# A change to a kernel

A Trainium2 kernel in raw Bass. Each change is traced through the code before it is run; then its result is given, and at the end why.

## The inputs

From the reference program:

~~~python
D_MODEL = 1024
BATCH = 1
SEQ = 512
DEPTH = 1
GRID_W = 64
CTX_LEN = 256
N_MIXERS = 4
N_MOD = 6
EPS = 1e-6
FFN_HIDDEN = -(-8 * D_MODEL // (3 * 256)) * 256
GLA_HEADS = 4
GLA_QK = D_MODEL // 2
GLA_VD = D_MODEL
GLA_DK = GLA_QK // GLA_HEADS
GLA_DV = GLA_VD // GLA_HEADS
GLA_RANK = 16
GLA_GATE_NORM = 16.0
GLA_CHUNK = 64
GLA_IN = 2 * GLA_QK + GLA_VD + D_MODEL + 2 * GLA_RANK
HY_SHORT = 3
HY_BANDS = 16
HY_EMB = 1 + 2 * HY_BANDS
HY_FILTER_DIM = 64
HY_DECAY_TARGET = 1e-2
HY_FAST_DECAY = 0.3
HY_SLOW_DECAY = 1.5
ML_HEADS = 4
ML_INNER = 2 * D_MODEL
ML_DH = ML_INNER // ML_HEADS
ML_BLOCK = 4
ML_NBLOCKS = ML_INNER // ML_BLOCK
ML_CONV = 3
ML_CHUNK = 64
S5_GROUP = 16
S5_GROUPS = D_MODEL // S5_GROUP
S5_STATE = 64
S5_DT_MIN = 1e-3
S5_DT_MAX = 1e-1
N_GLA = (DEPTH + 3) // N_MIXERS
N_HY = (DEPTH + 2) // N_MIXERS
N_ML = (DEPTH + 1) // N_MIXERS
N_S5 = DEPTH // N_MIXERS
MIX_WIDTH = D_MODEL
POOL_WIDTH = MIX_WIDTH // 2
POOL_WINDOWS = (2, 4, 8, 16)
RET_HEADS = 4
def setup_inputs(seed=0):
    out = dict(first_inputs(seed))
    for name, value in second_inputs(seed + 1).items():
        if name != "x":
            out[name + "_2"] = value
    return out
def setup_inputs(seed=0):
    import zlib
    import numpy as np
    out = dict(_drawn_inputs(seed))
    spreads = {}
    factors = {'gla_norm_g': 5.065,
     'ffn1_norm_2': 3.046,
     'pool_scale_2': 2.761,
     'ret_norm_2': 4.333,
     'ffn2_norm_2': 3.824}
    for name, (base, spread) in spreads.items():
        noise = np.random.default_rng([zlib.crc32(name.encode()), seed]).standard_normal(out[name].shape)
        drawn = base * np.exp(spread * noise) if base else spread * noise
        out[name] = jnp.asarray(drawn.astype(out[name].dtype))
    for name, factor in factors.items():
        out[name] = (out[name] * factor).astype(out[name].dtype)
    return out
~~~

## The kernel

This version passes the check below. Parts that the changes do not touch are left out, as marked.

~~~python
from contextlib import ExitStack, contextmanager
import numpy as np
import concourse.bass as bass
from concourse import mybir
ALU = mybir.AluOpType
ACT = mybir.ActivationFunctionType
F32 = mybir.dt.float32
F32R = mybir.dt.float32r
U32 = mybir.dt.uint32
P = 128
D = 1024
T = 512
TC = 256
KD = D // P
F = 2816
KF = F // P
UC = 256
CPU = UC // P
# ... lines 19 to 24 left out
NCH = T // CHUNK
# ... lines 26 to 33 left out
for _name, _w in (("c", 2 * KD), ("mod_b", 6 * KD), ("norm_g", 4 * KD), ("b_gate", 2 * HG), ("gla_g", 2),
                  ("ffn1_g", KD), ("mix_g", KD), ("pool_scale", 4), ("ret_g", 4), ("ffn2_g", KD),
                  ("final_g", KD)):
    COLS[_name] = _n
    _n += _w
NCOLS = _n
GATE_ORDER = [d * HG + h for h in range(HG) for d in range(2)]
class Counts:
    def __init__(self, eng):
        self.eng, self.n, self.i, self.per = eng, {}, None, {}
    def expect(self, sem, more=1):
        self.n[sem] = self.n.get(sem, 0) + more
    def has(self, sem):
        return self.n.get(sem, 0) > 0
    def now(self, sem, back=0):
        value = self.n.get(sem, 0) - back
        assert value > 0, str(sem)
        if self.i is not None and self.per.get(sem, 0):
            value = self.i * self.per[sem] + value
        return value
    def next(self, sem, more=1):
        self.expect(sem, more)
        return self.now(sem)
    def upto(self, sem, value):
        self.n[sem] = max(value, self.n.get(sem, 0))
        return self.now(sem)
# ... lines 60 to 66 left out
        for sem, n in self.n.items():
# ... lines 68 to 71 left out
def build(nc, a):
    with ExitStack() as ctx:
        sems = {}
        def sem(name):
            if name not in sems:
                sems[name] = ctx.enter_context(nc.semaphore(name))
            return sems[name]
        top = [256]
        def place(name, shape, dtype=F32, at=None):
            size = int(np.prod(shape[1:])) * 4
            if at is None:
                at = top[0]
                top[0] += (size + 31) // 32 * 32
            assert at + size <= nc.sbuf_usable_end, (name, at, size)
            return nc.alloc_sbuf_tensor_at(name, shape, dtype, offset=at)
        def here(size):
            at = top[0]
            top[0] += size
            return at
        KB = 1024
        base = nc.sbuf_base
        top[0] = (base + 31) // 32 * 32
        w_raw = [place(f"w_raw{s}", [P, KD, UC]) for s in range(2)]
        w_hi = [place(f"w_hi{s}", [P, KD, UC], F32R) for s in range(2)]
        w_lo = [place(f"w_lo{s}", [P, KD, UC], F32R) for s in range(2)]
        mod_raw = place("mod_raw", [P, KD, P])
        xT = place("xT", [P, KD, T])
        act_at = here(32 * KB)
        a_hi = place("a_hi", [P, KD, T], F32R, act_at)
        a_lo = place("a_lo", [P, KD, T], F32R, act_at + 16 * KB)
        y_ffn = place("y_ffn", [P, KD, T], F32, act_at)
# ... lines 103 to 108 stand in the diff
        vc = [place(f"vc{s}", [P, 2, DV], F32, big + (12 + 2 * s) * KB) for s in range(2)]
        qT = place("qT", [P, HG, T], F32, big + 16 * KB)
        v = place("v", [P, PAIRS, D], F32, big + 24 * KB)
# ... lines 112 to 125 left out
        sr = place("sr", [P, KD, T], F32, big + 64 * KB)
# ... lines 127 to 143 left out
        tmp = [place(f"tmp{s}", [P, T]) for s in range(4)]
        col4 = place("col4", [P, 16])
        root4 = place("root4", [P, 16])
# ... lines 147 to 152 stand in the diff
        mod = place("mod", [P, 6 * KD, 2])
        gain = place("gain", [P, 5, KD])
        end16 = place("end16", [P, HG])
        sc = place("sc", [P, KD, 2])
        ident = place("ident", [P, P])
        ones = place("ones", [P, P])
        masks = place("masks", [P, 2, P])
        reset = place("reset", [P, T])
        one = place("one", [P, 1])
        bank = [ctx.enter_context(nc.psum_tensor(f"bank{b}", [P, T], F32)) for b in range(8)]
        ready = [sem(f"bank_ready{b}") for b in range(8)]
        free = [sem(f"bank_free{b}") for b in range(8)]
        raw_loaded = [sem(f"raw_loaded{s}") for s in range(2)]
# ... lines 166 to 171 stand in the diff
        mix_loaded, stored = sem("mix_constants_loaded"), sem("out_stored")
        const_set, silu_c_done, mods_done = sem("constants_set"), sem("silu_c_done"), sem("modulation_done")
        sq_streamed, sq_stream_used = sem("square_streamed"), sem("square_stream_used")
        var_done, root_done, diag_done = sem("mean_square_done"), sem("inverse_root_done"), sem("diagonal_done")
        y_squared, sum_step = sem("y_squared"), sem("square_sum_step")
        y_scaled, x_added = sem("y_scaled"), sem("x_added")
        scaled, norm_hi, norm_lo = sem("norm_scaled"), sem("norm_hi_done"), sem("norm_lo_done")
        silu_done, prod_done, gate_hi, gated = sem("silu_done"), sem("product_done"), sem("gated_hi_done"), sem("gated_done")
        chunk_done, sq_done = sem("chunk_done"), sem("chunk_squared")
        pair_done = [sem(f"column_pair_done{j}") for j in range(2)]
        rank_hi, rank_lo, glr_hi = sem("rank_hi_done"), sem("rank_lo_done"), sem("glr_hi_done")
        act_step, dve_step = sem("act_step"), sem("dve_step")
# ... lines 184 to 194 left out
        sums_ready, roots_ready = sem("square_sums_ready"), sem("roots_spread")
# ... lines 196 to 204 left out
        half_summed, out_done = sem("half_pair_summed"), sem("out_chunk_done")
        def col(name, j=0, n=1):
            return cols[:, COLS[name] + j:COLS[name] + j + n]
        def flat(t):
            return t[:].rearrange("p a b -> p (a b)")
# ... lines 210 to 217 left out
        def _(sp):
            cnt = Counts(sp)
            sp.dma_start(cols[:], a["cols"]).then_inc(cols_loaded, 16)
            sp.dma_start(xT[:], a["x_fm"]).then_inc(x_loaded, 16)
            sp.dma_start(cT[:], a["ctx_fm"]).then_inc(c_loaded, 16)
            sp.dma_start(ident[:], a["ident"]).then_inc(consts_loaded, 16)
            def load(s, src, width=UNIT):
                sp.wait_ge(hi_done[s], cnt.next(hi_done[s]))
                sp.wait_ge(lo_done[s], cnt.next(lo_done[s]))
                sp.dma_start(flat(w_raw[s])[:, 0:width], src).then_inc(raw_loaded[s], 16)
            def load_tile(j):
# ... lines 229 to 245 stand in the diff
                    m = n + 2
                    load(m % 2, a["gla_in"][m] if m < 12 else a["gla_out"][m - 12])
# ... lines 248 to 250 left out
            def ffn(w_in, w_out):
                both = {x[s]: 1 for x in (hi_done, lo_done) for s in range(2)}
                with cnt.loop(F // UC, both) as i:
                    for s in range(2):
                        load(s, w_in[bass.ds(i * 2 + s, 1)].rearrange("u p w -> p (u w)"))
                with cnt.loop(D // UC, {x: 2 for x in both}) as i:
                    for j, (k0, k1) in enumerate(OUT_PARTS):
                        src = w_out[bass.ds(i, 1), :, k0 * UC:k1 * UC].rearrange("u p w -> p (u w)")
                        load(j % 2, src, (k1 - k0) * UC)
            ffn(a["ffn0_in"], a["ffn0_out"])
            ffn(a["ffn1_in"], a["ffn1_out"])
            for n in range(10):
                load(n % 2, a["mix_in"][n])
                if n == 1:
                    sp.wait_ge(chunk_done, 2 * KD)
                    for dst, name in ((trig, "trig"), (decay, "decay"), (pool_w, "pool_w"), (pool_n, "pool_n")):
                        sp.dma_start(dst[:], a[name]).then_inc(mix_loaded, 16)
# ... lines 268 to 270 left out
            for m in range(KD):
                sp.wait_ge(out_done, m + 1)
                sp.dma_start(a["out"][:, m], y_ffn[:, m]).then_inc(stored, 16)
            sp.wait_ge(stored, 16 * KD)
# ... lines 275 to 284 left out
        def _(pe):
            cnt = Counts(pe)
            filled = [False] * 8
            def take(b):
                if filled[b]:
                    pe.wait_ge(free[b], cnt.next(free[b]))
                filled[b] = True
            def mm(out, lhs, rhs, first, last):
                return pe.matmul(out, lhs, rhs, start=first, stop=last, skip_group_check=True)
            def mm3(out, lhs, rhs, first, last):
                mm(out, lhs[0], rhs[0], first, False)
                mm(out, lhs[0], rhs[1], False, False)
# ... lines 297 to 303 stand in the diff
                order = [(k, c) for k in range(KD) for c in range(CPU)] if by_chunk else \
                        [(k, c) for c in range(CPU) for k in range(KD)]
                for k, c in order:
                    if by_chunk is norm_lo and c == 0:
                        pe.wait_ge(norm_lo, cnt.next(norm_lo))
                    if by_chunk is mixed_lo and c == 0 and k >= KD - HR:
                        pe.wait_ge(mixed_lo, cnt.upto(mixed_lo, k + 1))
# ... lines 311 to 316 stand in the diff
                return m
            def broadcast(b, n, diag):
                pe.wait_ge(diag_done, cnt.next(diag_done))
                mm(bank[b][:, 0:n], ones[:], diag[:, 0:n], True, True).then_inc(roots_ready, 1)
            def stats_streamed(b, n):
                for m in range(KD):
                    pe.wait_ge(sq_streamed, cnt.next(sq_streamed))
# ... lines 324 to 336 stand in the diff
            broadcast(6, T, tmp[3])
# ... lines 338 to 350 stand in the diff
                    pe.wait_ge(norm_lo, cnt.next(norm_lo))
                    m = mm3(bank[b][:, 0:n], (wr_hi[:, k], wr_lo[:, k]), (parts[0][:, k], parts[1][:, k]), k == 0, k == KD - 1)
                m.then_inc(glr_ready, 1)
# ... lines 354 to 360 stand in the diff
                        for k in range(KD):
# ... lines 362 to 368 stand in the diff
            pe.wait_ge(free[4], cnt.next(free[4]))
            filled[3] = filled[4] = False
            gla_unit(1, (3, 4), 5)
            pe.wait_ge(rank_lo, 3)
            def gates(i):
                g = GATE_ORDER[i]
                for part, c0, n in ((0, 0, T), (1, T, TC)):
                    x = 3 + 2 * part + i % 2
                    take(x)
                    filled[x] = False
# ... lines 379 to 382 left out
                    mm(bank[x][:, 0:n], wg[:, g * P:(g + 1) * P], glr[:, c0:c0 + n], True, True).then_inc(gates_ready, 1)
# ... lines 384 to 389 left out
            def context_keys(h):
                pe.wait_ge(ctx_key, cnt.next(ctx_key))
                pe.wait_ge(log_gate, cnt.upto(log_gate, 2 * (2 * h + 3) if h < 2 else 16))
                for j in range(4):
                    m = pe.transpose(bank[5][:, j * P:(j + 1) * P], dec_k[0][0][:, j * P:(j + 1) * P], ident[:])
                m.then_inc(ctx_keys_ready, 1)
            def v_unit(h):
                s = h % 2
                context_keys(h)
                if h < 2:
                    gates(4 + 2 * h)
# ... lines 401 to 406 stand in the diff
                            m = mm3(bank[b][:, j * DV:(j + 1) * DV],
# ... lines 408 to 414 stand in the diff
                filled[2] = False
                pe.wait_ge(log_gate, cnt.upto(log_gate, 12 if h == 0 else 16))
                take(6)
                for d in range(2):
                    for t in range(2):
                        m = mm(bank[6][:, d * DV:(d + 1) * DV], dec_k[0][1][:, (2 * d + t) * P:(2 * d + t + 1) * P],
                               vc[h % 2][:, t], t == 0, t == 1)
                m.then_inc(ctx_state_ready, 1)
# ... lines 423 to 430 stand in the diff
            def scores(n):
                qd, kd, ke = dec_k[n % 2]
# ... lines 433 to 439 left out
                for t in range(PAIRS):
                    m = mm(bank[4][:, t * P:(t + 1) * P], kd[:, t * P:(t + 1) * P], qd[:, t * P:(t + 1) * P], True, True)
                m.then_inc(scan_scores, 1)
            def scan(n):
                h, d, g = head_of(n)
                order = range(NCH) if d == 0 else range(NCH)[::-1]
# ... lines 446 to 492 left out
                scan(n)
            pe.wait_ge(o_summed, cnt.next(o_summed, HG))
            for h in range(HG):
                m = token_sums(4, PAIRS * h, tmp[h], T, True, True)
            m.then_inc(sums_ready, 1)
# ... lines 498 to 505 stand in the diff
                stats_streamed(5, T)
                broadcast(5, T, tmp[3])
            pe.wait_ge(sum_step, cnt.next(sum_step, KD))
            for b in range(4):
                take(b)
                filled[b] = False
            double_norm()
            def ffn(final=False):
                def group(by_chunk=None):
                    if cnt.has(silu_done):
                        pe.wait_ge(silu_done, cnt.now(silu_done))
                    unit(0, (0, 1), (a_hi, a_lo), by_chunk, silu_in)
                    cnt.expect(silu_done, CPU)
                    if cnt.has(gated):
                        pe.wait_ge(gated, cnt.now(gated))
                    unit(1, (2, 3), (a_hi, a_lo), None, up_ready)
                    cnt.expect(gated, CPU)
                    filled[0] = filled[1] = filled[2] = filled[3] = False
                def out_body():
                    for j in range(2):
                        pe.wait_ge(pair_done[j], cnt.now(pair_done[j]))
# ... lines 527 to 532 stand in the diff
                                    m = mm3(bank[b][:], weights(s, k - k0, c), (g_hi[:, k], g_lo[:, k]), k == 0, k == KF - 1)
                                if k1 == KF:
                                    m.then_inc(out_ready, 1)
                            if k1 < KF:
                                m.then_inc(unit_used[s], 1)
                        cnt.expect(pair_done[j])
# ... lines 539 to 545 stand in the diff
                    out_body()
                    out_body()
                else:
                    with cnt.loop(2, {lo_done[0]: 4, lo_done[1]: 4, pair_done[0]: 1, pair_done[1]: 1}):
                        out_body()
                pe.wait_ge(pair_done[1], cnt.now(pair_done[1]))
# ... lines 552 to 555 left out
            for n in range(6):
                banks = ((0, 1), (2, 3))[n % 2]
# ... lines 558 to 577 left out
            for g in range(4):
# ... lines 579 to 581 left out
                mm(bank[6][:], pool_w[:, g], pool_u[g][:], True, True).then_inc(pool_mapped, 1)
# ... lines 583 to 642 left out
            for n in range(4):
                for b in range(4):
                    filled[b] = False
                if n >= 2:
                    pe.wait_ge(pair_done[n % 2], cnt.upto(pair_done[n % 2], base[n % 2] + 1))
                unit(n % 2, ((0, 1), (2, 3))[n % 2], (m_hi, m_lo), mixed_lo if n == 0 else None, mix_out)
            for j in range(2):
                pe.wait_ge(pair_done[j], cnt.upto(pair_done[j], base[j] + 2))
# ... lines 651 to 656 left out
        def _(act):
            cnt = Counts(act)
            def split_hi(s):
                act.wait_ge(raw_loaded[s], cnt.next(raw_loaded[s], 16))
                nc.scalar.activation(flat(w_hi[s]), flat(w_raw[s]), ACT.Copy).then_inc(hi_done[s], 1)
            def stream_squares(src, n, summed=False):
                for m in range(KD):
# ... lines 664 to 667 left out
                    nc.scalar.activation(tmp[m % 2][:, 0:n], src[:, m], ACT.Square).then_inc(sq_streamed, 1)
                cnt.expect(sq_stream_used)
            def norm_his(dst, n, shift=None):
                for m in range(KD):
                    act.wait_ge(scaled, cnt.next(scaled))
                    if shift is None:
                        ins = nc.scalar.activation(dst[:, m], tmp[m % 2][:, 0:n], ACT.Copy)
                    else:
                        ins = nc.scalar.activation(dst[:, m], tmp[m % 2][:, 0:n], ACT.Identity, bias=shift(m))
# ... lines 677 to 685 left out
            act.wait_ge(cols_loaded, 16)
            nc.scalar.activation(flat(sc), col("c", 0, 2 * KD), ACT.Silu).then_inc(silu_c_done, 1)
# ... lines 688 to 695 stand in the diff
            norm_his(hc_hi, TC, lambda m: mod[:, m, 1:2])
            split_hi(1)
# ... lines 698 to 700 left out
            def gate_logs(i):
                g = GATE_ORDER[i]
                parts = [(part, tmp[2 * part + i % 2][:, 0:n]) for part, n in ((0, T), (1, TC))]
# ... lines 704 to 710 left out
                for part, t in parts:
                    act.wait_ge(abs_done, cnt.now(abs_done, 1 - part))
                    nc.scalar.activation(t, t, ACT.Exp, scale=-1.0).then_inc(act_step, 1)
                    cnt.expect(act_step)
                for part, t in parts:
                    act.wait_ge(act_step, cnt.now(act_step, 1 - part))
# ... lines 717 to 735 left out
            for h in range(HG):
# ... lines 737 to 745 left out
                nc.scalar.activation(dec_k[0][1][:], bank[5][:], ACT.Copy).then_inc(ctx_tok, 1)
# ... lines 747 to 792 left out
            for m in range(KD):
                act.wait_ge(scaled, cnt.next(scaled))
                nc.scalar.activation(a_hi[:, m], sr[:, m], ACT.Copy).then_inc(norm_hi, 1)
            for n in range(4):
                for c in range(CPU):
# ... lines 798 to 800 left out
                    if m >= 2:
                        act.wait_ge(sum_step, cnt.next(sum_step))
                    nc.scalar.activation(tmp[m % 2][:], bank[b][:], ACT.Square).then_inc(y_squared, 1)
# ... lines 804 to 810 left out
            def ffn(final=False):
                def group():
                    split_hi(1)
                    if cnt.has(gated):
                        act.wait_ge(gated, cnt.now(gated))
                    for c in range(CPU):
                        act.wait_ge(silu_in, cnt.next(silu_in))
                        nc.scalar.activation(tmp[c][:], bank[c][:], ACT.Silu).then_inc(silu_done, 1)
# ... lines 819 to 821 left out
                def out_body(final=False):
                    for j in range(2):
                        split_hi(1)
                        act.wait_ge(unit_used[0], cnt.next(unit_used[0]))
                        split_hi(0)
                        act.wait_ge(unit_used[1], cnt.next(unit_used[1]))
                        split_hi(1)
                        if not (final and j == 1):
                            act.wait_ge(unit_used[0], cnt.next(unit_used[0]))
# ... lines 831 to 833 left out
                with cnt.loop(F // UC - 1, {raw_loaded[0]: 16, raw_loaded[1]: 16, gated: CPU,
# ... lines 835 to 838 left out
                    out_body(True)
                else:
# ... lines 841 to 848 stand in the diff
            ffn()
            norm_his(a_hi, T)
# ... lines 851 to 858 left out
            for n in range(2):
                for b in (2 * n, 2 * n + 1):
                    t = 2 * (b % 2)
                    act.wait_ge(ready[b], cnt.next(ready[b]))
                    nc.scalar.activation(vr[:, t:t + 2, n * UC:(n + 1) * UC],
# ... lines 864 to 880 left out
            def mixed_upper(h):
                act.wait_ge(scaled, cnt.next(scaled))
# ... lines 883 to 901 left out
        def _(dve):
            cnt = Counts(dve)
            V = nc.vector
            def split_lo(s):
                dve.wait_ge(hi_done[s], cnt.next(hi_done[s]))
                V.tensor_tensor(flat(w_lo[s]), flat(w_raw[s]), flat(w_hi[s]).bitcast(F32), ALU.subtract).then_inc(lo_done[s], 1)
            def mean_square(b, n, width):
                dve.wait_ge(sums_ready, cnt.next(sums_ready))
                V.tensor_scalar(col4[:, 0:n], bank[b][:, 0:n], 1.0 / width, EPS, ALU.mult, ALU.add).then_inc(var_done, 1)
            def diagonal(dst, n, c0=0):
                V.tensor_tensor(dst[:, 0:n * P].rearrange("p (t q) -> p t q", q=P), spread(ident[:], 1, [P, n, P]),
                                spread(root4[:, c0:c0 + n], 2, [P, n, P]), ALU.mult).then_inc(diag_done, 1)
# ... lines 914 to 918 left out
            def norm_parts(src, b, gains, n, hi, lo, shift=None):
                def lower(m):
# ... lines 921 to 923 left out
                    if shift is None:
                        V.tensor_tensor(lo[:, m], t, up, ALU.subtract).then_inc(norm_lo, 1)
                        cnt.expect(norm_lo)
                    else:
                        V.scalar_tensor_tensor(lo[:, m], t, shift(m), up, ALU.add, ALU.subtract).then_inc(norm_lo, 1)
                        cnt.expect(norm_lo)
                for m in range(KD):
                    if m >= 2:
                        dve.wait_ge(norm_lo, cnt.now(norm_lo))
                    V.scalar_tensor_tensor(tmp[m % 2][:, 0:n], src[:, m], gains(m), bank[b][:, 0:n], ALU.mult, ALU.mult).then_inc(scaled, 1)
# ... lines 934 to 940 left out
            dve.wait_ge(consts_loaded, 16)
            mean_square(6, PAIRS, D)
            dve.wait_ge(root_done, cnt.next(root_done))
            diagonal(tmp[3], PAIRS)
            mean_square(5, 2, D)
            dve.wait_ge(root_done, cnt.next(root_done))
            diagonal(dec_k[0][2], 2)
            dve.wait_ge(roots_ready, cnt.next(roots_ready, 2))
            dve.wait_ge(rank_hi, cnt.next(rank_hi))
            V.tensor_tensor(flat(wr_lo), small_raw[:, 0], flat(wr_hi).bitcast(F32), ALU.subtract).then_inc(rank_lo, 1)
            dve.wait_ge(rank_hi, cnt.next(rank_hi))
# ... lines 952 to 959 stand in the diff
            for u in range(2):
                V.scalar_tensor_tensor(gain[:, u], mod[:, KD:2 * KD, u], 1.0, col("norm_g", 0, KD), ALU.add, ALU.mult).then_inc(mods_done, 1)
                cnt.expect(mods_done)
            dve.wait_ge(mods_done, cnt.now(mods_done))
            norm_parts(xT, 6, lambda m: gain[:, 0, m:m + 1], T, a_hi, a_lo, lambda m: mod[:, m, 0:1])
            dve.wait_ge(norm_lo, cnt.now(norm_lo))
# ... lines 966 to 975 left out
            V.tensor_copy(kcT[:, 0:2].rearrange("p a b -> p (a b)"), bank[2][:]).then_inc(free[2], 1)
            split_lo(0)
            dve.wait_ge(ready[5], cnt.next(ready[5]))
            V.tensor_copy(kcT[:, 2:4].rearrange("p a b -> p (a b)"), bank[5][:]).then_inc(free[5], 1)
            split_lo(1)
            dve.wait_ge(consts_loaded, 48)
            def log_gates(i):
                g = GATE_ORDER[i]
                parts = ((G, 0, T), (Gc, 1, TC))
                for dst, part, n in parts:
                    dve.wait_ge(abs_done, cnt.next(abs_done))
                    V.tensor_scalar(dst[:, g], bank[3 + 2 * part + i % 2][:, 0:n], col("b_gate", g), 0.0, ALU.add, ALU.min).then_inc(log_min, 1)
                    cnt.expect(log_min)
                for dst, part, n in parts:
                    dve.wait_ge(ln_done, cnt.next(ln_done))
                    dve.wait_ge(log_min, cnt.now(log_min, 1 - part))
                    V.tensor_tensor(dst[:, g], dst[:, g], tmp[2 * part + i % 2][:, 0:n], ALU.subtract).then_inc(log_gate, 1)
                    cnt.expect(log_gate)
                for dst, part, n in parts:
                    dve.wait_ge(log_gate, cnt.now(log_gate, 1 - part))
                    x = dst[:, g, ::-1] if part == 0 and g >= HG else dst[:, g]
                    keep = reset[:] if part == 0 else one[:, 0:1].to_broadcast([P, n])
                    V.tensor_tensor_scan(x, keep, x, 0.0, ALU.mult, ALU.add).then_inc(scanned, 1)
                    cnt.expect(scanned)
                if g < HG:
                    dve.wait_ge(scanned, cnt.now(scanned))
                    V.tensor_scalar(end16[:, g:g + 1], Gc[:, g, TC - 1:TC], 1.0 / GATE_NORM, None, ALU.mult).then_inc(ctx_end, 1)
# ... lines 1003 to 1008 left out
            for h in range(HG):
                dve.wait_ge(ctx_exp, cnt.next(ctx_exp, 2))
                V.memset(dec_k[0][0][:, TC:TC + 1], 1.0).then_inc(dve_step, 1)
                dve.wait_ge(dve_step, cnt.next(dve_step))
                e = dec_k[0][0][:].rearrange("p (d t) -> p d t", d=2)
                V.tensor_tensor(e, e, spread(kcT[:, h], 1, [P, 2, TC]), ALU.mult).then_inc(ctx_key, 1)
# ... lines 1015 to 1018 left out
                V.tensor_copy(flat(vc[h % 2]), bank[2][:]).then_inc(free[2], 1)
# ... lines 1020 to 1028 left out
            def decayed(n, j):
# ... lines 1030 to 1032 left out
                if j == 0:
                    V.tensor_tensor(ke[:], ke[:], kT[:, h], ALU.mult).then_inc(dec_done, 1)
# ... lines 1035 to 1046 left out
            for d in range(2):
                V.memset(flat(st[d]), 0.0).then_inc(dve_step, 1)
                dve.wait_ge(dve_step, cnt.next(dve_step))
# ... lines 1050 to 1055 left out
            dve.wait_ge(mod_used, cnt.next(mod_used, 3 * KD))
            V.tensor_tensor(mod[:, 2 * KD:5 * KD, 0], bank[7][:, 0:3 * KD], col("mod_b", 2 * KD, 3 * KD), ALU.add).then_inc(free[7], 1)
            cnt.expect(free[7])
            dve.wait_ge(free[7], cnt.now(free[7]))
            V.tensor_tensor(gain[:, 2], mod[:, 2 * KD:3 * KD, 0], col("norm_g", KD, KD), ALU.mult)
            V.scalar_tensor_tensor(gain[:, 3], mod[:, 4 * KD:5 * KD, 0], 1.0, col("norm_g", 2 * KD, KD), ALU.add, ALU.mult).then_inc(dve_step, 1)
            dve.wait_ge(dve_step, cnt.next(dve_step))
            dve.wait_ge(silu_r, cnt.next(silu_r))
            def scan(n):
                h, d, g = head_of(n)
                order = range(NCH) if d == 0 else range(NCH)[::-1]
# ... lines 1067 to 1069 left out
                for j in range(NCH - 1):
                    w = 7 * n + j
                    dve.wait_ge(kv_ready, cnt.next(kv_ready))
                    if j:
                        dve.wait_ge(state_done, cnt.now(state_done))
# ... lines 1075 to 1079 left out
                    V.scalar_tensor_tensor(state[w % 4][:], prev, ends[n % 2][:, c:c + 1], bank[6 + j % 2][:, 0:DV],
                                           ALU.mult, ALU.add).then_inc(state_done, 1)
# ... lines 1082 to 1093 left out
            for h in range(HG):
                diagonal(tmp[h], PAIRS, PAIRS * h)
            def lower_o(m):
                dve.wait_ge(norm_hi, cnt.next(norm_hi))
                V.tensor_tensor(a_lo[:, m], sr[:, m], a_hi[:, m].bitcast(F32), ALU.subtract).then_inc(norm_lo, 1)
                cnt.expect(norm_lo)
            for m in range(KD):
                if m % 2 == 0:
                    dve.wait_ge(roots_ready, cnt.next(roots_ready))
                V.tensor_tensor(sr[:, m], sr[:, m], bank[4 + m // 2][:], ALU.mult).then_inc(scaled, 1)
                cnt.expect(scaled)
# ... lines 1105 to 1118 stand in the diff
            dve.wait_ge(mod_used, cnt.next(mod_used, KD))
            V.tensor_tensor(mod[:, 5 * KD:, 0], bank[7][:, 3 * KD:4 * KD], col("mod_b", 5 * KD, KD), ALU.add).then_inc(dve_step, 1)
            dve.wait_ge(dve_step, cnt.next(dve_step))
            V.tensor_tensor(gain[:, 4], mod[:, 5 * KD:, 0], col("norm_g", 3 * KD, KD), ALU.mult).then_inc(dve_step, 1)
            dve.wait_ge(dve_step, cnt.next(dve_step))
            def double_norm(y, c, gains, shift=None):
                stats(6, tmp[3])
                for m in range(KD + 1):
                    if m < KD:
                        V.scalar_tensor_tensor(y[:, m], y[:, m], gain[:, c, m:m + 1], bank[6][:], ALU.mult, ALU.mult).then_inc(y_scaled, 1)
                        cnt.expect(y_scaled)
                    if m:
                        dve.wait_ge(y_scaled, cnt.now(y_scaled, 1 if m < KD else 0))
                        V.tensor_tensor(xT[:, m - 1], xT[:, m - 1], y[:, m - 1], ALU.add).then_inc(x_added, 1)
                stats(5, tmp[3])
                norm_parts(xT, 5, gains, T, a_hi, a_lo, shift)
            def sum_pair(banks, chunks, half, to_x, j):
                dst = xT if to_x else y_ffn
                for c in range(CPU):
# ... lines 1138 to 1141 left out
                    at = dst[:, chunks[c]]
                    if len(at.shape) == 3:
                        at = at.rearrange("p o t -> p (o t)")
                    b = bank[banks[c]][:]
                    if not to_x:
                        ins = V.tensor_scalar(at, b, 1.0, None, ALU.mult)
                    else:
                        ins = V.scalar_tensor_tensor(at, b, 0.5 if half else 1.0, at, ALU.mult, ALU.add)
                    ins.then_inc(chunk_done, 1)
                    cnt.expect(chunk_done)
                dve.wait_ge(pair_done[1 - j], cnt.now(pair_done[1 - j]))
                for c in range(CPU):
                    at = dst[:, chunks[c]]
                    if len(at.shape) == 3:
                        at = at.rearrange("p o t -> p (o t)")
                    dve.wait_ge(chunk_done, cnt.now(chunk_done, 1 - c))
                    V.tensor_tensor(tmp[c][:], at, at, ALU.mult).then_inc(sq_done, 1)
                    cnt.expect(sq_done)
                for c in range(CPU):
# ... lines 1161 to 1167 stand in the diff
                    split_lo(1)
                    split_lo(0)
                    for c in range(CPU):
                        dve.wait_ge(silu_done, cnt.next(silu_done))
                        dve.wait_ge(up_ready, cnt.next(up_ready))
                        if cnt.has(gated):
                            dve.wait_ge(gated, cnt.now(gated, 1 - c))
                        V.tensor_tensor(tmp[2 + c][:], tmp[c][:], bank[2 + c][:], ALU.mult).then_inc(prod_done, 1)
                        cnt.expect(prod_done)
                        V.tensor_tensor(hidden(g_hi, m0, c), tmp[c][:], bank[2 + c][:], ALU.mult).then_inc(gate_hi, 1)
                        cnt.expect(gate_hi)
                    for c in range(CPU):
                        dve.wait_ge(prod_done, cnt.now(prod_done, 1 - c))
                        dve.wait_ge(gate_hi, cnt.now(gate_hi, 1 - c))
                        V.tensor_tensor(hidden(g_lo, m0, c), tmp[2 + c][:], hidden(g_hi, m0, c).bitcast(F32), ALU.subtract).then_inc(gated, 1)
                        cnt.expect(gated)
# ... lines 1184 to 1190 left out
                        chunks = [bass.ds(i * 4 + (2 * j + c), 1) if not isinstance(i, int) else 4 * i + 2 * j + c for c in range(CPU)]
                        sum_pair((4 + 2 * j, 5 + 2 * j), chunks, True, to_x, j)
                def hidden(t, m0, c):
# ... lines 1194 to 1207 stand in the diff
                else:
                    with cnt.loop(2, {hi_done[0]: 4, hi_done[1]: 4, out_ready: 2 * CPU, chunk_done: 2 * CPU,
                                      sq_done: 2 * CPU, half_summed: 2, pair_done[0]: 1, pair_done[1]: 1}) as i:
# ... lines 1211 to 1215 left out
            stats(6, tmp[3])
            norm_parts(xT, 6, lambda m: col("mix_g", m), T, a_hi, a_lo)
            split_lo(1)
            dve.wait_ge(mix_loaded, 64)
            def pooling(g):
# ... lines 1221 to 1224 left out
                while s < w:
                    nxt = tmp[2 + turn]
                    V.tensor_copy(nxt[:, 0:s], cur[:, 0:s])
                    V.tensor_tensor(nxt[:, s:T], cur[:, s:T], cur[:, 0:T - s], ALU.add).then_inc(dve_step, 1)
                    dve.wait_ge(dve_step, cnt.next(dve_step))
                    cur, s, turn = nxt, 2 * s, 1 - turn
                V.tensor_tensor(cur[:, 0:16], cur[:, 0:16], pool_n[:, g], ALU.mult).then_inc(dve_step, 1)
                dve.wait_ge(dve_step, cnt.next(dve_step))
                V.scalar_tensor_tensor(u[:], cur[:], 1.0 / w, u[:], ALU.mult, ALU.subtract).then_inc(pooled, 1)
                cnt.expect(pooled)
                dve.wait_ge(pooled, cnt.now(pooled))
            def rotate(n):
                dst = kr if n < 4 else qr
                for c in range(CPU):
# ... lines 1239 to 1242 left out
                    if cnt.has(roped):
                        dve.wait_ge(roped, cnt.now(roped, 1 if c == 0 else 0))
                    V.tensor_tensor(t[0:64, :], b[64:128, :], trig[64:128, 1], ALU.mult)
                    V.tensor_tensor(t[64:128, :], b[0:64, :], trig[0:64, 1], ALU.mult)
                    V.tensor_tensor(dst[:, h], b[:], trig[:, 0], ALU.mult).then_inc(dve_step, 1)
                    dve.wait_ge(dve_step, cnt.next(dve_step))
                    V.tensor_tensor(dst[:, h], dst[:, h], t[:], ALU.add).then_inc(roped, 1)
# ... lines 1250 to 1270 left out
            def ret_decayed_scores(h):
                dve.wait_ge(ret_scored, cnt.next(ret_scored))
                V.tensor_tensor(ret_p[h % 2][:].rearrange("p (t q) -> p t q", q=P), bank[4][:].rearrange("p (t q) -> p t q", q=P),
                                spread(decay[:, 2, h], 1, [P, RCH, P]), ALU.mult).then_inc(ret_scores, 1)
            def ret_state(h):
# ... lines 1276 to 1278 left out
                V.tensor_scalar(r[:, 0], bank[7][:, 0:P], 1.0, None, ALU.mult).then_inc(r_state, 1)
                cnt.expect(r_state)
                for t in (1, 2):
                    dve.wait_ge(r_state, cnt.now(r_state))
                    V.scalar_tensor_tensor(r[:, t], r[:, t - 1], whole, bank[7][:, t * P:(t + 1) * P], ALU.mult, ALU.add).then_inc(r_state, 1)
                    cnt.expect(r_state)
            def ret_gated(h):
# ... lines 1286 to 1289 left out
                V.scalar_tensor_tensor(gr[:, h], bank[h % 2][:], col("ret_g", h), gr[:, h], ALU.mult, ALU.mult).then_inc(ret_o, 1)
                cnt.expect(ret_o)
            def ret_norm(h):
# ... lines 1293 to 1296 left out
                dve.wait_ge(ret_o, cnt.now(ret_o))
                V.tensor_tensor(gr[:, h], gr[:, h], bank[6][:], ALU.mult).then_inc(scaled, 1)
# ... lines 1299 to 1301 left out
            for g in range(4):
                dve.wait_ge(mixed_hi, cnt.next(mixed_hi))
                V.scalar_tensor_tensor(m_lo[:, g], bank[6][:], col("pool_scale", g), m_hi[:, g].bitcast(F32),
                                       ALU.mult, ALU.subtract).then_inc(mixed_lo, 1)
# ... lines 1306 to 1318 left out
            for h in range(1, HR):
# ... lines 1320 to 1322 left out
                ret_norm(h - 1)
                ret_gated(h)
# ... lines 1325 to 1331 stand in the diff
                if n < 3:
                    split_lo(n % 2)
            stats(6, tmp[3])
            norm_parts(xT, 6, lambda m: col("ffn2_g", m), T, a_hi, a_lo)
            ffn(True, final=True)
            stats(6, tmp[3])
            for m in range(KD):
                V.scalar_tensor_tensor(y_ffn[:, m], xT[:, m], col("final_g", m), bank[6][:], ALU.mult, ALU.mult).then_inc(out_done, 1)
def _units(w):
    n = w.shape[1] // UC
    return w.reshape(KD, P, n, UC).transpose(2, 1, 0, 3).reshape(n, P, UNIT)
# ... lines 1343 to 1351 left out
def _constants():
# ... lines 1353 to 1355 left out
    masks = np.stack([same & (j <= i), same & (j >= i)], 1).astype(f)
    reset = np.ones((P, T), f)
# ... lines 1358 to 1403 left out
        "mod01": _units(mod[:, :2 * D]), "mod25": _tiles(mod[:, 2 * D:]),
# ... lines 1405 to 1427 left out
~~~

## The check

Each version is built for the chip and then run in the instruction-level simulator with its race detector on. The run must end, and the outputs must be finite and agree with the reference within bounds. A version can fail by a data race, a semaphore race, a deadlock, NaN or inf, wrong values, a read of memory that it has not written, or a refusal by the build. The simulator fills memory that was never written with NaN and refuses most reads of bytes that still belong to an earlier tile.

## Change 1, to the kernel above

~~~diff
--- before.py
+++ after.py
@@ -103,6 +103,8 @@
         big = here(88 * KB)
         g_hi = place("g_hi", [P, KF, T], F32R, big)
         g_lo = place("g_lo", [P, KF, T], F32R, big + 44 * KB)
+        mod_w = [place(f"mod_w{n}", [P, KD, UC], F32, at) for n, at in
+                 enumerate([act_at + 8 * KB * n for n in range(4)] + [big + n * KB for n in (8, 16, 40, 56)])]
         kT = place("kT", [P, HG, T], F32, big)
         cT = place("cT", [P, KD, TC], F32, big)
         kcT = place("kcT", [P, HG, TC], F32, big + 8 * KB)
@@ -147,6 +149,7 @@
         power = place("power", [P, 16])
         dec_k = [[place(f"{x}0", [P, T]) for x in ("qd", "kd", "ke")],
                  [place(f"{x}1", [P, T], F32, big + (8 + 2 * j) * KB) for j, x in enumerate(("qd", "kd", "ke"))]]
+        sq_sum = dec_k[0][0]
         ret_q, ret_k, ret_p = ([tmp[j], dec_k[0][i]] for i, j in enumerate((0, 1, 3)))
         ends = [place(f"ends{s}", [P, NCH]) for s in range(2)]
         cols = place("cols", [P, NCOLS])
@@ -166,6 +169,8 @@
         hi_done = [sem(f"weight_hi_done{s}") for s in range(2)]
         lo_done = [sem(f"weight_lo_done{s}") for s in range(2)]
         unit_used = [sem(f"unit_used{s}") for s in range(2)]
+        mod_w_loaded = [sem(f"mod_weights_loaded{n}") for n in range(8)]
+        mod_w_used = sem("mod_weights_used")
         mod_loaded, mod_used = sem("mod_tile_loaded"), sem("mod_tile_used")
         cols_loaded, x_loaded, c_loaded = sem("cols_loaded"), sem("x_loaded"), sem("context_loaded")
         rank_loaded, consts_loaded = sem("rank_weights_loaded"), sem("constants_loaded")
@@ -229,17 +234,14 @@
                 if j:
                     sp.wait_ge(mod_used, cnt.next(mod_used))
                 sp.dma_start(flat(mod_raw), a["mod25"][j]).then_inc(mod_loaded, 16)
-            for n in range(10):
-                s = n % 2
-                if n >= 2:
-                    sp.wait_ge(unit_used[s], cnt.next(unit_used[s]))
-                src = a["mod01"][n] if n < 8 else a["gla_in"][n - 8]
-                sp.dma_start(flat(w_raw[s]), src).then_inc(raw_loaded[s], 16)
+            for n in range(8):
+                sp.dma_start(flat(mod_w[n]), a["mod01"][n]).then_inc(mod_w_loaded[n], 16)
                 if n == 3:
                     sp.dma_start(small_raw[:], a["rank_w"]).then_inc(rank_loaded, 16)
-                if n == 5:
-                    sp.dma_start(masks[:], a["masks"]).then_inc(consts_loaded, 16)
-                    sp.dma_start(reset[:], a["reset"]).then_inc(consts_loaded, 16)
+            for n in range(2):
+                sp.dma_start(flat(w_raw[n]), a["gla_in"][n]).then_inc(raw_loaded[n], 16)
+            sp.dma_start(masks[:], a["masks"]).then_inc(consts_loaded, 16)
+            sp.dma_start(reset[:], a["reset"]).then_inc(consts_loaded, 16)
             load_tile(0)
             for n in range(16):
                 if n + 2 < 16:
@@ -297,7 +299,12 @@
                 return mm(out, lhs[1], rhs[0], False, last)
             def weights(s, k, c):
                 return w_hi[s][:, k, c * P:(c + 1) * P], w_lo[s][:, k, c * P:(c + 1) * P]
-            def unit(s, banks, acts, by_chunk=None, says=None):
+            def mod_tile(j):
+                pe.wait_ge(mod_loaded, cnt.next(mod_loaded, 16))
+                for k in range(KD):
+                    m = mm(bank[7][:, j:j + 1], mod_raw[:, k], sc[:, k, 0:1], k == 0, k == KD - 1)
+                m.then_inc(mod_used, 1)
+            def unit(s, banks, acts, by_chunk=None, says=None, tile=None):
                 pe.wait_ge(lo_done[s], cnt.next(lo_done[s]))
                 for b in banks:
                     take(b)
@@ -311,6 +318,8 @@
                     m = mm3(bank[banks[c]][:], weights(s, k, c), (acts[0][:, k], acts[1][:, k]), k == 0, k == KD - 1)
                     if k == KD - 1:
                         m.then_inc(says or ready[banks[c]], 1)
+                    if tile is not None and order.index((k, c)) == KD - 1:
+                        mod_tile(tile)
             def token_sums(b, col0, src, n, first, last):
                 for j in range(n // P):
                     m = mm(bank[b][:, col0 + j:col0 + j + 1], src[:, j * P:(j + 1) * P], ones[:, 0:1], first and j == 0, last)
@@ -324,13 +333,8 @@
                     ins = token_sums(b, 0, tmp[m % 2], n, m == 0, m == KD - 1)
                     ins.then_inc(sq_stream_used if m < KD - 1 else sums_ready, 1)
             def stats_summed(b):
-                token_sums(b, 0, tmp[2], T, True, True).then_inc(sums_ready, 1)
+                token_sums(b, 0, sq_sum, T, True, True).then_inc(sums_ready, 1)
                 broadcast(b, T, tmp[3])
-            def mod_tile(j):
-                pe.wait_ge(mod_loaded, cnt.next(mod_loaded, 16))
-                for k in range(KD):
-                    m = mm(bank[7][:, j:j + 1], mod_raw[:, k], sc[:, k, 0:1], k == 0, k == KD - 1)
-                m.then_inc(mod_used, 1)
             pe.wait_ge(const_set, 3)
             stats_streamed(6, T)
             stats_streamed(5, TC)
@@ -338,13 +342,12 @@
             broadcast(5, TC, dec_k[0][2])
             pe.wait_ge(silu_c_done, 1)
             for n in range(8):
-                s = n % 2
-                pe.wait_ge(raw_loaded[s], cnt.next(raw_loaded[s], 16))
+                pe.wait_ge(mod_w_loaded[n], 16)
                 for c in range(CPU):
                     j = CPU * n + c
                     for k in range(KD):
-                        m = mm(bank[7][:, 2 * j:2 * j + 2], w_raw[s][:, k, c * P:(c + 1) * P], sc[:, k], k == 0, k == KD - 1)
-                m.then_inc(unit_used[s], 1)
+                        m = mm(bank[7][:, 2 * j:2 * j + 2], mod_w[n][:, k, c * P:(c + 1) * P], sc[:, k], k == 0, k == KD - 1)
+            m.then_inc(mod_w_used, 1)
             pe.wait_ge(rank_lo, 1)
             for b, n, parts in ((3, T, (a_hi, a_lo)), (4, TC, (hc_hi, hc_lo))):
                 for k in range(KD):
@@ -354,7 +357,7 @@
             filled[3] = filled[4] = True
             def gla_unit(n, banks, cx):
                 s = n % 2
-                unit(s, banks, (a_hi, a_lo))
+                unit(s, banks, (a_hi, a_lo), tile=2 * n)
                 if cx is not None:
                     take(cx)
                     for c in range(CPU):
@@ -362,7 +365,6 @@
                             m = mm3(bank[cx][:, c * TC:(c + 1) * TC], weights(s, k, c), (hc_hi[:, k], hc_lo[:, k]),
                                     k == 0, k == KD - 1)
                     m.then_inc(ready[cx], 1)
-                mod_tile(2 * n)
                 mod_tile(2 * n + 1)
             gla_unit(0, (0, 1), 2)
             pe.wait_ge(free[3], cnt.next(free[3]))
@@ -401,6 +403,8 @@
                     gates(5 + 2 * h)
                 pe.wait_ge(lo_done[s], cnt.next(lo_done[s]))
                 for b, tiles, parts in ((0, (0, 1), (a_hi, a_lo)), (1, (2, 3), (a_hi, a_lo)), (2, (0, 1), (hc_hi, hc_lo))):
+                    if b == 1:
+                        mod_tile(8 + 2 * h)
                     take(b)
                     for j, t in enumerate(tiles):
                         for k in range(KD):
@@ -408,7 +412,6 @@
                                     (parts[0][:, k, t * P:(t + 1) * P], parts[1][:, k, t * P:(t + 1) * P]),
                                     (w_hi[s][:, k], w_lo[s][:, k]), k == 0, k == KD - 1)
                     m.then_inc(ready[b], 1)
-                mod_tile(8 + 2 * h)
                 mod_tile(9 + 2 * h)
                 pe.wait_ge(ctx_tok, cnt.upto(ctx_tok, h + 1))
                 take(2)
@@ -423,8 +426,7 @@
             for h in range(HG):
                 v_unit(h)
             for n in range(4):
-                unit(n % 2, ((0, 1), (3, 4))[n % 2], (a_hi, a_lo))
-                mod_tile(16 + 2 * n)
+                unit(n % 2, ((0, 1), (3, 4))[n % 2], (a_hi, a_lo), tile=16 + 2 * n)
                 mod_tile(17 + 2 * n)
             filled[7] = True
             filled[3] = filled[4] = False
@@ -498,8 +500,7 @@
             for h in range(HG):
                 broadcast(4 + h, T, tmp[h])
             for n in range(4):
-                unit(n % 2, ((0, 1), (2, 3))[n % 2], (a_hi, a_lo), norm_lo if n == 0 else None)
-                mod_tile(24 + 2 * n)
+                unit(n % 2, ((0, 1), (2, 3))[n % 2], (a_hi, a_lo), norm_lo if n == 0 else None, tile=24 + 2 * n)
                 mod_tile(25 + 2 * n)
             def double_norm():
                 stats_summed(6)
@@ -527,6 +528,8 @@
                         for q, (k0, k1) in enumerate(OUT_PARTS):
                             s = q % 2
                             pe.wait_ge(lo_done[s], cnt.next(lo_done[s]))
+                            if k1 == KF:
+                                pe.wait_ge(gated, cnt.now(gated))
                             for c in range(CPU):
                                 b = 4 + 2 * j + c
                                 for k in range(k0, k1):
@@ -539,7 +542,7 @@
                 group(norm_lo)
                 with cnt.loop(F // UC - 1, {lo_done[0]: 1, lo_done[1]: 1, silu_done: CPU, gated: CPU}):
                     group()
-                pe.wait_ge(gated, cnt.now(gated))
+                pe.wait_ge(gated, cnt.now(gated, CPU))
                 for j in range(2):
                     cnt.expect(pair_done[j])
                 if final:
@@ -688,8 +691,6 @@
             act.wait_ge(rank_loaded, 16)
             nc.scalar.activation(flat(wr_hi), small_raw[:, 0], ACT.Copy).then_inc(rank_hi, 1)
             nc.scalar.activation(wg_hi[:], small_raw[:, 1], ACT.Copy).then_inc(rank_hi, 1)
-            for s in range(2):
-                cnt.expect(raw_loaded[s], 4 * 16)
             act.wait_ge(mods_done, cnt.next(mods_done))
             norm_his(a_hi, T, lambda m: mod[:, m, 0:1])
             split_hi(0)
@@ -841,8 +842,6 @@
                     with cnt.loop(2, {raw_loaded[0]: 64, raw_loaded[1]: 64, unit_used[0]: 4, unit_used[1]: 2,
                                       out_ready: 2 * CPU}):
                         out_body()
-            cnt.expect(unit_used[0], 4)
-            cnt.expect(unit_used[1], 4)
             double_norm_act(lambda m: mod[:, 3 * KD + m, 0:1])
             ffn()
             double_norm_act(None)
@@ -952,8 +951,7 @@
             V.tensor_copy(wg[0:64, :], wg_hi[0:64, :].bitcast(F32)).then_inc(rank_lo, 1)
             V.tensor_tensor(wg[64:128, :], small_raw[64:128, 1], wg_hi[64:128, :].bitcast(F32), ALU.subtract).then_inc(rank_lo, 1)
             dve.wait_ge(cols_loaded, 16)
-            dve.wait_ge(unit_used[0], cnt.next(unit_used[0], 4))
-            dve.wait_ge(unit_used[1], cnt.next(unit_used[1], 4))
+            dve.wait_ge(mod_w_used, 1)
             V.tensor_tensor(mod[:, 0:2 * KD], bank[7][:, 0:4 * KD].rearrange("p (j v) -> p j v", v=2),
                             spread(col("mod_b", 0, 2 * KD), 2, [P, 2 * KD, 2]), ALU.add).then_inc(dve_step, 1)
             dve.wait_ge(dve_step, cnt.next(dve_step))
@@ -1105,14 +1103,14 @@
                 if m:
                     lower_o(m - 1)
             lower_o(KD - 1)
-            V.memset(tmp[2][:], 0.0).then_inc(dve_step, 1)
+            V.memset(sq_sum[:], 0.0).then_inc(dve_step, 1)
             dve.wait_ge(dve_step, cnt.next(dve_step))
             for n in range(4):
                 for c in range(CPU):
                     dve.wait_ge(y_squared, cnt.next(y_squared))
                     if cnt.has(sum_step):
                         dve.wait_ge(sum_step, cnt.now(sum_step))
-                    V.tensor_tensor(tmp[2][:], tmp[2][:], tmp[c][:], ALU.add).then_inc(sum_step, 1)
+                    V.tensor_tensor(sq_sum[:], sq_sum[:], tmp[c][:], ALU.add).then_inc(sum_step, 1)
                     cnt.expect(sum_step)
                 if n < 3:
                     split_lo(n % 2)
@@ -1161,7 +1159,7 @@
                     dve.wait_ge(sq_done, cnt.now(sq_done, 1 - c))
                     if c:
                         dve.wait_ge(half_summed, cnt.now(half_summed))
-                    V.tensor_tensor(tmp[2][:], tmp[2][:], tmp[c][:], ALU.add).then_inc(pair_done[j] if c else half_summed, 1)
+                    V.tensor_tensor(sq_sum[:], sq_sum[:], tmp[c][:], ALU.add).then_inc(pair_done[j] if c else half_summed, 1)
                     cnt.expect(pair_done[j] if c else half_summed)
             def ffn(to_x, final=False):
                 def group(m0):
@@ -1194,14 +1192,14 @@
                     if isinstance(m0, int):
                         return t[:, m0 + c]
                     return t[:, bass.ds(m0 * CPU + (CPU + c), 1)].rearrange("p o t -> p (o t)")
+                for j in range(2):
+                    V.memset(sq_sum[:, j * (T // 2):(j + 1) * (T // 2)], 0.0).then_inc(pair_done[j], 1)
+                    cnt.expect(pair_done[j])
                 group(0)
                 with cnt.loop(F // UC - 1, {hi_done[0]: 1, hi_done[1]: 1, up_ready: CPU, silu_done: CPU,
                                             prod_done: CPU, gate_hi: CPU, gated: CPU}) as i:
                     group(i)
                 dve.wait_ge(gated, cnt.now(gated))
-                for j in range(2):
-                    V.memset(tmp[2][:, j * (T // 2):(j + 1) * (T // 2)], 0.0).then_inc(pair_done[j], 1)
-                    cnt.expect(pair_done[j])
                 if final:
                     out_body(0)
                     out_body(1, True)
@@ -1325,7 +1323,7 @@
                 if h + 1 < HR:
                     ret_state(h + 1)
             ret_norm(HR - 1)
-            V.memset(tmp[2][:], 0.0).then_inc(dve_step, 1)
+            V.memset(sq_sum[:], 0.0).then_inc(dve_step, 1)
             dve.wait_ge(dve_step, cnt.next(dve_step))
             for n in range(4):
                 sum_pair((2 * (n % 2), 2 * (n % 2) + 1), (CPU * n, CPU * n + 1), False, True, n % 2)
~~~

### Trace

1. Hunks, in order.
 - Placement: eight `mod_w` buffers of 8·256·4 = 8 KiB, four over `a_hi`/`a_lo`, four at big+8, +16, +40 and +56 KiB.
 - `sq_sum = dec_k[0][0]` names an existing buffer.
 - New semaphores `mod_w_loaded[0..7]` and `mod_w_used`.
 - SP: eight modulation loads into `mod_w` without waits; `w_raw` gets gla_in 0 and 1 at once; masks and reset follow.
 - PE: `mod_tile` is defined earlier; `unit` gains `tile`, run after order index 7; it writes bank 7.
 - PE: `stats_summed` reads `sq_sum`; the modulation loop reads `mod_w` and no longer increments `unit_used`.
 - PE: `gla_unit`, `v_unit`, the four following units and the four gla_out units move their even tile earlier.
 - PE ffn: the wait on `gated` is relaxed by CPU, and a full wait is added before the last part.
 - ACT: the `expect` calls on `raw_loaded` (64) and `unit_used` (4) go.
 - DVE: the `unit_used` waits become `mod_w_used`; the running sum moves from `tmp[2]` to `sq_sum`; the ffn memsets move before `group(0)`.

2. Do the `mod_w` buffers meet live bytes? `a_hi`/`a_lo` are first written by `norm_his` and `norm_parts` after `mods_done`. DVE reaches these after `dve.wait_ge(mod_w_used, 1)`, attached to the last modulation matmul. The Trainium skill's TensorE page says matmuls complete in program order, so this covers all eight buffers. `cT` occupies big+0..8 KiB and `mod_w4` starts at big+8 KiB. `kcT`, `qT` and `vc` are written later. The placements on lines 112 to 125 are left out, so +40 and +56 cannot be tested against all names there.

3. Do the counts still agree? `w_raw[s]` now receives its first `raw_loaded` increment from gla_in, and ACT's first `split_hi(s)` waits for 16 with the 64 removed. SP's next `load` waits for `hi_done` 1 and `lo_done` 1, the first split. For `unit_used`, PE drops four increments per slot, and ACT and DVE drop four each. In the looped `out_body`, ACT waits twice on slot 0 and once on slot 1 per j. The loop's 4 and 2 per two j agree. The counts close.

4. Bank 7 in the modulation phase: columns 0..31 are copied by DVE into `mod`, which reaches `mods_done` before the norm. `gla_unit(0)` needs the normed `a_hi` and `a_lo`, so tile 0 at order index 7 comes after that copy. The columns are each complete before the next `start`, so the shared zero region does no harm there.

5. Could the earlier tiles deadlock? Unit n with no `by_chunk` has order index 7 = (k 7, c 0). Tile 0 is loaded before the SP loop. The printed `load_tile` waits for the previous `mod_used`; the exact interleaving with `load` is on omitted lines. An earlier consumption of an even tile adds no need for a signal from later in its own unit, as far as the printed lines show. The `m` inside `mod_tile` is local, so the unit's `then_inc` goes where it did.

6. Units 8 to 11 take tiles 16..23, still before `filled[7] = True` and the scans. DVE then copies columns 0..23 and raises `free[7]`. The scan's later writes to bank 7 are ordered by that.

7. Gla_out units: tiles 24, 26, 28 and 30 now run inside `unit`. What else uses bank 7 there? Just before, PE runs `for h in range(HG): broadcast(4 + h, T, tmp[h])`, so h = 3 fills `bank[7][:, 0:512]`. DVE reads it in `V.tensor_tensor(sr[:, m], sr[:, m], bank[4 + m // 2][:], ALU.mult)` for m = 6 and m = 7, over all 512 columns.

8. When does PE write tile 24? For n = 0, `by_chunk` is `norm_lo`, so `order` runs k outermost: (0,0), (0,1), (1,0), (1,1), (2,0), (2,1), (3,0), (3,1). Index KD-1 = 7 is (3,1). PE waits once per k at c == 0, so only four of this phase's `norm_lo` increments have been required. The next instruction group is `mod_tile(24)`: it waits for `mod_loaded` and writes `bank[7][:, 24:25]` with `start` on k = 0.

9. Where is DVE after four `norm_lo`? `if m: lower_o(m - 1)` issues `lower_o(3)` in trip m = 4, after `sr[:, 4]` was multiplied from bank 6. Trips m = 5 (bank 6), 6 (bank 7) and 7 (bank 7) follow. The fourth `norm_lo` thus says nothing of the two reads of bank 7.

10. Does another wait order them? `unit` takes `banks` (0, 1), not 7. `mod_loaded` for tile 24 comes from SP, whose printed gate is `mod_used`, and has no term for DVE's multiply. The `broadcast` waits on `diag_done` come before the reads. `norm_hi` and `scaled` are not waited for by PE inside this unit. In the reverse direction, DVE waits for `mod_used` total 3·KD before the scans and KD more only after this loop, so it does not hold its reads until the tile is written. Nothing joins the two accesses.

11. The earlier order was `unit(...)` followed by `mod_tile(24)`. That unit required the wait at k = 7, hence `lower_o(7)`, which follows the m = 7 multiply. The move took that protection away. Effects on the chip: column 24 of the broadcast inverse root is replaced by a modulation value before m = 6 or 7 may read it. In addition the PSUM page of the Trainium skill states that a TensorE write and a VectorE access in one bank and quadrant at the same time raise `PSUM_COLLISION`. Tiles 25 to 31 come after (7, 1) of the first unit and are ordered.

12. `sq_sum` in the gla_out phase: `dec_k[0][0]` was last a scan operand, and PE's reads precede the `roots_ready` signals DVE waited for before its memset. In the mixing phase it is `ret_q[1]`, last read by PE for h = 3, whose result bank DVE consumed in `ret_gated(3)` before the memset. It closes.

13. The ffn memset before `group(0)`: products use `tmp[2]` and `tmp[3]`, now disjoint from `sq_sum`. PE's previous read of `sq_sum` raised `sums_ready`, which the preceding `stats` on DVE uses. DVE's bank 5 reads in `norm_parts` precede the memsets that raise `pair_done`.

14. The relaxed `gated` wait: 11 groups of 2 chunks; total minus 2 covers chunks 0..19. Chunks 20 and 21 are read in the part with `k1 == KF`, behind the full wait, provided `OUT_PARTS` (left out) puts both in its last part. The value is constant inside `cnt.loop(2, ...)` because `gated` is not among its keys. DVE's last `split_lo(0)` precedes its products, so PE's first part causes no cycle.

15. Ranking: the unordered bank 7 pair of `mod_tile(24)` against the m = 6 and m = 7 multiplies is missing on every schedule, whichever access comes first. Wrong values would only be its consequence. The other places close or depend on left-out placements. The forecast is a race report in the gla_out stage.

Verdict before the run: it fails with a data race (chance of passing: 4 in 100).

### Result

The version failed with a semaphore race.

~~~text
SemaphoreRace: DVE (I-6755) waits for semaphore $139 constants_loaded >= 16, which can be met by SP (I-162) (incremented it to 16) and also by SP (I-175) (incremented it to 48): on hardware the wait may pass after either.
~~~

## Trying a fix

The message says that DVE's wait for constants_loaded >= 16, taken before `mean_square(6, PAIRS, D)`, is met by the `ident` load (I-162, 16) or by I-175 (48), the last of `masks` and `reset`. The change set this off: those two loads stood at n == 5, behind `unit_used` waits that PE met only after DVE's `diag_done`, hence after DVE's wait. Now SP issues them with no wait. They must follow DVE's wait again. `mod_w_used` has one increment, after every modulation matmul, and restores all the old order; a split semaphore might miss a left-out wait for 48. The same slip, an event hoisted past the wait that ordered it, is in steps 8 to 11: `mod_tile(24)` ran after four `norm_lo` instead of eight, before DVE's bank 7 reads were ordered.

~~~diff
--- before.py
+++ after.py
@@ -241,4 +241,5 @@
             for n in range(2):
                 sp.dma_start(flat(w_raw[n]), a["gla_in"][n]).then_inc(raw_loaded[n], 16)
+            sp.wait_ge(mod_w_used, 1)
             sp.dma_start(masks[:], a["masks"]).then_inc(consts_loaded, 16)
             sp.dma_start(reset[:], a["reset"]).then_inc(consts_loaded, 16)
@@ -501,5 +502,7 @@
                 broadcast(4 + h, T, tmp[h])
             for n in range(4):
-                unit(n % 2, ((0, 1), (2, 3))[n % 2], (a_hi, a_lo), norm_lo if n == 0 else None, tile=24 + 2 * n)
+                unit(n % 2, ((0, 1), (2, 3))[n % 2], (a_hi, a_lo), norm_lo if n == 0 else None, tile=24 + 2 * n if n else None)
+                if n == 0:
+                    mod_tile(24)
                 mod_tile(25 + 2 * n)
             def double_norm():
~~~

The two loads now follow DVE's wait through `diag_done`, PE's broadcast and `mod_w_used`. Everything PE needs for that signal is issued by SP earlier, so no cycle appears, and no count changes. Tile 24 again follows all eight `norm_lo`, after the bank 7 reads, while the other even tiles stay early. The main risk is a further hidden fault: a `mod_w` placement against left-out names, or the relaxed `gated` wait against `OUT_PARTS`. Chance of passing: 77 in 100.

The patched version passed the check.

The run confirms that no race is reported with both hunks in place (the patched version was not run on a chip). It does not prove the `mod_tile(24)` hunk, never tested alone. The patch cures the fault but orders more than needed: `masks`, `reset`, `load_tile(0)` and later SP loads wait for all eight `mod_w` units. "They must follow DVE's wait again" is too strict: it would also be enough for SP to wait for `consts_loaded` >= 16, so that the two loads follow the landing of `ident`, which is what DVE's wait counts. "Every modulation matmul" is false: `mod_tile` matmuls come later. A left-out wait for 48 was a guess.

## Why change 1 failed

The deciding rule is in the message and in the Trainium skill's DMA page: with DMAs in flight on one semaphore, a count can fill from the wrong one. Before the change, SP's second wait on `unit_used[1]` protected these lines, since PE raises it only after `broadcast(6, T, tmp[3])`. A chip could let DVE read `ident` before it lands. That harm was not run.

The trace in hindsight. Step 1 listed "masks and reset follow", but no later step took that up. Step 3 recounted `raw_loaded` and `unit_used`, ended "The counts close", and never counted `constants_loaded`. The removal of `if n >= 2: sp.wait_ge(unit_used[s], ...)` was followed up only for live bytes in step 2 and for the counts in step 3, without asking what else those waits held back. The printed lines sufficed: `sp.dma_start(ident[:], ...)` and the two later loads share `consts_loaded`, and DVE waits for 16 and later for 48.

Steps 7 to 11 found a second fault that survives rechecking. No run reported it: the failing run stopped at the semaphore race, and the patched version already ran `mod_tile(24)` after the whole first gla_out unit. Step 15 ranked this fault first only because the earlier one was missed, and its sentence that the other places "close or depend on left-out placements" is false: the wait on `constants_loaded` for 16 does not close, and its lines are printed. Its forecast of a race report in the gla_out stage, and the verdict of a data race, did not come true.

To carry over. When a change removes waits before DMA issues, list every semaphore those DMAs increment. For each one shared with an earlier DMA, check for any wait on a partial count that the later issue is still ordered after that wait, or after the completion of the DMAs that the wait counts.
